# A change to a kernel

A Trainium2 kernel in Tile. Each change is traced through the code before it is run; then its result is given, and at the end why.

## The inputs

From the reference program:

~~~python
D_MODEL = 1024
BATCH = 1
SEQ = 1024
DEPTH = 2
D_MIX = D_MODEL
DN_HEADS = 4
DN_HEAD_DIM = 128
DN_WIDTH = DN_HEADS * DN_HEAD_DIM
DN_CONV = 4
CHUNK = 64
SC_WIDTH = D_MIX - DN_WIDTH
SC_GROUPS = 4
SC_GROUP_DIM = SC_WIDTH // SC_GROUPS
SC_CONV = 3
D_FF = ((8 * D_MODEL + 3 * 256 - 1) // (3 * 256)) * 256
W_IN_COLS = 4 * DN_WIDTH + 2 * DN_HEADS + 3 * SC_WIDTH
EPS = 1e-6
kernel_name = 'hybrid_gdn_shortconv_swiglu'
_drawn_inputs = setup_inputs
def setup_inputs(seed: int = 0) -> dict:
    key = jax.random.key(seed)
    ks = jax.random.split(key, 16)
    f32 = jnp.float32
    def nrm(k, shape, scale):
        return jax.random.normal(k, shape, f32) * scale
    def gain(k, shape):
        return 1.0 + 0.02 * jax.random.normal(k, shape, f32)
    x = nrm(ks[0], (BATCH, SEQ, D_MODEL), 1.0)
    norm1_g = gain(ks[1], (DEPTH, D_MODEL))
    w_in = nrm(ks[2], (DEPTH, D_MODEL, W_IN_COLS), D_MODEL ** -0.5)
    dn_conv_w = nrm(ks[3], (DEPTH, DN_CONV, 3 * DN_WIDTH), DN_CONV ** -0.5)
    dn_a_log = jnp.log(jax.random.uniform(ks[4], (DEPTH, DN_HEADS), f32, 1.0, 16.0))
    dt = jnp.exp(jax.random.uniform(ks[5], (DEPTH, DN_HEADS), f32, math.log(1e-3), math.log(1e-1)))
    dn_dt_bias = dt + jnp.log(-jnp.expm1(-dt))
    dn_norm_g = gain(ks[6], (DEPTH, DN_HEAD_DIM))
    sc_conv_w = nrm(ks[7], (DEPTH, SC_CONV, SC_WIDTH), SC_CONV ** -0.5)
    sc_norm_g = gain(ks[8], (DEPTH, SC_WIDTH))
    w_out = nrm(ks[9], (DEPTH, D_MIX, D_MODEL), D_MIX ** -0.5)
    norm2_g = gain(ks[10], (DEPTH, D_MODEL))
    ffn_w_gate = nrm(ks[11], (DEPTH, D_MODEL, D_FF), D_MODEL ** -0.5)
    ffn_w_up = nrm(ks[12], (DEPTH, D_MODEL, D_FF), D_MODEL ** -0.5)
    ffn_w_down = nrm(ks[13], (DEPTH, D_FF, D_MODEL), D_FF ** -0.5)
    final_norm_g = gain(ks[14], (D_MODEL,))
    return {'x': x, 'norm1_g': norm1_g, 'w_in': w_in, 'dn_conv_w': dn_conv_w,
            'dn_a_log': dn_a_log, 'dn_dt_bias': dn_dt_bias, 'dn_norm_g': dn_norm_g,
            'sc_conv_w': sc_conv_w, 'sc_norm_g': sc_norm_g, 'w_out': w_out,
            'norm2_g': norm2_g, 'ffn_w_gate': ffn_w_gate, 'ffn_w_up': ffn_w_up,
            'ffn_w_down': ffn_w_down, 'final_norm_g': final_norm_g}
def setup_inputs(seed=0):
    import zlib
    import numpy as np
    out = dict(_drawn_inputs(seed))
    spreads = {}
    factors = {'dn_norm_g': 5.197, 'sc_norm_g': 3.296, 'norm2_g': 3.07, 'final_norm_g': 2.871}
    for name, (base, spread) in spreads.items():
        noise = np.random.default_rng([zlib.crc32(name.encode()), seed]).standard_normal(out[name].shape)
        drawn = base * np.exp(spread * noise) if base else spread * noise
        out[name] = __import__('jax').numpy.asarray(drawn.astype(out[name].dtype))
    for name, factor in factors.items():
        out[name] = (out[name] * factor).astype(out[name].dtype)
    return out
~~~

## The kernel

This version passes the check below. Parts that the changes do not touch are left out, as marked.

~~~python
from contextlib import ExitStack
import concourse.bass as bass
import concourse.tile as tile
from concourse import mybir
from concourse.masks import make_identity
from concourse._compat import with_exitstack
F32 = mybir.dt.float32
F32R = mybir.dt.float32r
I32 = mybir.dt.int32
AF = mybir.ActivationFunctionType
ALU = mybir.AluOpType
AX = mybir.AxisListType
PSUM = bass.MemoryType.PSUM
DRAM = bass.MemoryType.DRAM
P = 128
T = 1024
D = 1024
KD = D // P
HALF = 512
NH = 4
NC = T // P
DFF = 2816
# ... lines 23 to 34 stand in the diff
GJ = 3
NG = 3
def dram_ap(t, offset, dims):
    a = t[:]
    return bass.AP(a.tensor, a.offset + offset, dims)
@with_exitstack
def tile_hybrid(ctx, tc, x, norm1_g, w_in, dn_conv_w, dn_a_log, dn_dt_bias, dn_norm_g,
                sc_conv_w, sc_norm_g, w_out, norm2_g, ffn_w_gate, ffn_w_up, ffn_w_down,
                final_norm_g, out):
    nc = tc.nc
    V, S, G, PE = nc.vector, nc.scalar, nc.gpsimd, nc.tensor
    dma = nc.sync.dma_start
    DEPTH = norm1_g.shape[0]
    const = ctx.enter_context(tc.tile_pool(name="const", bufs=1))
    ring = ctx.enter_context(tc.tile_pool(name="ring", bufs=4))
    hpool = ctx.enter_context(tc.tile_pool(name="hpool", bufs=NHB))
    wp = ctx.enter_context(tc.tile_pool(name="wp", bufs=1))
# ... lines 52 to 58 stand in the diff
        if tag == "h":
            return hpool.tile([P, HALF], dt, tag=tag, name=name)
        if tag == "pre":
            t = prep_.tile([P, 16 + HALF], dt, tag=tag, name=name)
            return t[0:shape[0], 0:shape[-1]] if len(shape) == 2 else t[:, 0:HALF].rearrange("p (c i) -> p c i", i=shape[-1])
        return wp.tile(list(shape), dt, tag=tag, bufs=SB[tag], name=name)
    def ps_(tag, name, shape=(P, HALF)):
        return pp.tile(list(shape), F32, tag=tag, bufs=PS[tag], name=name)
    dram = ctx.enter_context(tc.tile_pool(name="dram", bufs=1, space=DRAM))
    ident = const.tile([P, P], F32, name="ident")
    make_identity(nc, ident)
    ones1 = const.tile([P, 1], F32, name="ones1")
    G.memset(ones1, 1.0)
    tri = const.tile([P, P], F32, name="tri")
    G.memset(tri, 1.0)
    G.affine_select(out=tri, in_=tri, compare_op=ALU.is_ge, fill=0.0, base=0,
                    pattern=[[1, P]], channel_multiplier=-1)
# ... lines 76 to 81 left out
    def c_norm1(l, k):
        return cst1[:, l * 8 + k:l * 8 + k + 1]
# ... lines 84 to 95 left out
    xd = dram.tile([P, KD, T], F32, name="xd")
# ... lines 97 to 110 left out
    def rsqrt(xin, shape, name, stream):
# ... lines 112 to 124 left out
        V.scalar_tensor_tensor(y, t, 1.5 * c, y, ALU.add, ALU.mult)
        return y
    def split_w(view, name, kd=KD, w=P, eng=None, tags=None):
        raw = ring.tile([P, kd, w], F32, tag="raw", bufs=3, name=f"raw_{name}")
        dma(raw, view)
        return split_raw(raw, name, eng, tags)
    def split_raw(raw, name, eng=None, tags=None):
        if tags:
            hi, lo = [sb(t, f"{p}_{name}", list(raw.shape), F32R) for t, p in zip(tags, ("hi", "lo"))]
        else:
            hi = ring.tile(list(raw.shape), F32R, tag="whi", bufs=3, name=f"hi_{name}")
            lo = ring.tile(list(raw.shape), F32R, tag="wlo", bufs=3, name=f"lo_{name}")
# ... lines 137 to 147 stand in the diff
        m = sm.tile([P, 4], F32, tag="rr", bufs=2, name=f"rr_{name}")
        V.tensor_scalar(m, ssq, 1.0 / D, EPS, ALU.mult, ALU.add)
        y = sm.tile([P, 4], F32, tag="rowr", bufs=4, name=f"rowr_{name}")
        V.tensor_copy(y, rsqrt(m, [P, 4], name, stream))
        return y
    def make_h(xs, r, gain, bc, name):
        for c in range(4):
            PE.matmul(bc[:, c * P:(c + 1) * P], lhsT=r[:, c:c + 1].broadcast_to([P, P]), rhs=ident,
                      start=True, stop=True)
        res = []
        for k in range(KD):
            hi, lo = hpair(name, k)
            t = sb("z", f"ht_{name}_{k}")
            V.scalar_tensor_tensor(t, xs(k), gain(k), bc, ALU.mult, ALU.mult)
            S.copy(hi, t)
            (G if k % 2 else V).tensor_tensor(lo, t, hi.bitcast(F32), ALU.subtract)
            res.append((hi, lo))
# ... lines 165 to 171 stand in the diff
        key = (l, name)
        if key not in pre_w:
            pre_w[key] = split_w(w_in[l][:, c0:c0 + w].rearrange("(k p) c -> p k c", p=P), name, w=w)
        return pre_w.pop(key)
    def w_in_early(l):
# ... lines 177 to 183 stand in the diff
        def split():
            both = sm.tile([P, KD, 16], F32R, tag="w_ba", bufs=1, name=f"w_ba{l}")
            S.copy(both[:, :, 0:8], raw)
            G.tensor_tensor(both[:, :, 8:16], raw, both[:, :, 0:8].bitcast(F32), ALU.subtract)
            pre_w[l, "ba"] = both
            for t, name, eng in raws:
                pre_w[l, name] = split_raw(t, name, eng)
        return split
    st1 = sb("rr0", "st1", (n_st1, P))
# ... lines 193 to 199 stand in the diff
    dma(st1[0:DEPTH * 8, :], norm1_g.rearrange("l (k p) -> (l k) p", p=P))
    dma(st1[DEPTH * 8:DEPTH * 16, :], norm2_g.rearrange("l (k p) -> (l k) p", p=P))
    dma(st1[DEPTH * 16:, :], dn_conv_w.rearrange("l j (c p) -> (l j c) p", p=P))
    dma(st2[0:DEPTH, :], dn_norm_g)
    dma(st2[DEPTH:DEPTH * 13, :], sc_conv_w.rearrange("l j (c p) -> (l j c) p", p=P))
    dma(st2[DEPTH * 13:DEPTH * 17, :], sc_norm_g.rearrange("l (c p) -> (l c) p", p=P))
    dma(st2[DEPTH * 17:, :], final_norm_g.rearrange("(k p) -> k p", p=P))
    dma(alog, bass.AP(dn_a_log.tensor, dn_a_log.offset, [[0, P], [NH, DEPTH], [1, NH]]))
    dma(dtb, bass.AP(dn_dt_bias.tensor, dn_dt_bias.offset, [[0, P], [NH, DEPTH], [1, NH]]))
    xp = [[None, None] for _ in range(4)]
    for c in range(4):
        for kk in range(2):
            xp[c][kk] = sb(("k", "q")[kk], f"xp_{c}_{kk}")
            dma(xp[c][kk], x[0, HALF + c * P:HALF + (c + 1) * P, kk * HALF:(kk + 1) * HALF])
# ... lines 214 to 227 stand in the diff
    for st, cst, n in ((st1, cst1, n_st1), (st2, cst2, n_st2)):
        ps = ps_("aux", "cps")
        PE.transpose(ps[:, :n], st, ident[:n, :n])
        V.tensor_copy(cst, ps[:, :n])
    split_early()
# ... lines 233 to 254 stand in the diff
    for t in yd + wd:
        dma(full_ap(t), zero)
    for l in range(DEPTH):
        if True:
            w_l = w_in[l]
            hs = [h0, h1]
            sh4 = [P, 4, P]
            def aux(name, shape=(P, HALF)):
                return ps_("aux", name, shape)
            def fx(name, shape=(P, HALF)):
                return ps_("fx", name, shape)
            def bank(tag):
                return lambda name, shape: ps_(tag, name, shape)
            def wcols(c0, n=P):
                return w_l[:, c0:c0 + n].rearrange("(k p) c -> p k c", p=P)
            beta = sm.tile([P, NC, NH], F32, tag="beta", name=f"beta{l}", bufs=1)
            gcum = sm.tile([P, NC, NH], F32, tag="gcum", name=f"gcum{l}", bufs=1)
            neta = sm.tile([P, NC, NH], F32, tag="neta", name=f"neta{l}", bufs=1)
            ngl = sm.tile([P, NC, NH], F32, tag="ngl", name=f"ngl{l}", bufs=1)
            def ba():
# ... lines 275 to 291 left out
                def st(tag):
                    return sm.tile(sh, F32, tag=f"ba_{tag}", bufs=1, name=f"{tag}{nm}")
# ... lines 294 to 298 left out
                y, w, s, s2, p_ = st("y"), st("w"), st("s"), st("e"), st("p")
# ... lines 300 to 307 left out
                for n in (13, 11, 9, 7, 5, 3, 1):
                    V.tensor_tensor(p_, p_, s2, ALU.mult)
                    V.tensor_scalar(p_, p_, 2.0 / n, None, ALU.add)
                V.tensor_tensor(p_, p_, s, ALU.mult)
                V.scalar_tensor_tensor(y, y, 0.0, p_, ALU.max, ALU.add)
                V.scalar_tensor_tensor(y, y, -1.0, alog[:, l:l + 1, :].broadcast_to(sh), ALU.mult, ALU.mult)
                gps = fx(f"gps{nm}")
                PE.matmul(gps[:, :32], lhsT=tri, rhs=y.rearrange("p c h -> p (c h)"), start=True, stop=True)
                V.tensor_copy(gcum, gps[:, :32].rearrange("p (c h) -> p c h", h=NH))
                gtp = fx(f"gtp{nm}", (32, HALF))
                PE.transpose(gtp[:, :P], gcum.rearrange("p c h -> p (c h)"), ident)
                grow = sm.tile([32, P], F32, tag="grow", bufs=1, name=f"grow{nm}")
                V.tensor_copy(grow, gtp[:, :P])
                dma(gd[:], grow)
# ... lines 322 to 330 stand in the diff
                if key not in halos:
                    halos[key] = sm.tile([P, 3], F32, tag=f"halo{key}", bufs=1, name=f"halo{key}_{l}")
                return halos[key]
            def conv_silu(ps, chan, key, half, dst, name):
                halo = halo_of(key)
                pre = sb("pre", f"pre_{name}", (P, 3 + HALF))
                if half == 0:
                    G.memset(pre[:, 0:3], 0.0)
                else:
                    V.tensor_copy(pre[:, 0:3], halo)
                S.copy(pre[:, 3:], ps)
                y = sb("y", f"y_{name}")
                S.activation(y, ps, AF.Copy, scale=c_conv(l, 3, chan))
                if half == 0:
                    V.tensor_copy(halo, pre[:, HALF:HALF + 3])
                for j in range(3):
                    V.scalar_tensor_tensor(y, pre[:, j:j + HALF], c_conv(l, j, chan), y, ALU.mult, ALU.add)
                th = pre[:, 0:HALF]
                S.activation(th, y, AF.Tanh, scale=0.5)
                V.scalar_tensor_tensor(dst, th, 1.0, y, ALU.add, ALU.mult)
            units = {}
            kvq_w = {}
            def kvq(hd, half, ty):
                c0, ch = {"k": (512, 4), "q": (0, 0), "v": (1024, 8)}[ty]
                if (hd, ty) not in kvq_w:
# ... lines 356 to 362 stand in the diff
                sq = sb("sqp", f"sq{nm}", sh4)
                for c in range(4):
                    S.activation(sq[:, c, :], ps[:, c, :], AF.Square, accum_out=dst[:, c:c + 1])
            def transposed(src, nm, bank):
                t = bank(nm, sh4)
                for c in range(4):
                    PE.transpose(t[:, c, :], src[:, c * P:(c + 1) * P], ident)
# ... lines 370 to 398 stand in the diff
                row = sb("row", f"row_{nm}", sh4)
# ... lines 400 to 432 stand in the diff
                ub = sb("ub", f"ub_{l}_{g}", (np_, B, B))
                yb = sb("yb", f"yb_{l}_{g}", (np_, B, B))
                tb = sb("tb", f"tb_{l}_{g}", (np_, B * B // 4))
                for i in range(4):
                    dma(ub[i * 4 * NB:(i + 1) * 4 * NB], diag_ap(ud[i]))
                G.memset(yb, 0.0)
                G.affine_select(out=yb, in_=yb, compare_op=ALU.not_equal, fill=1.0, base=0,
                                pattern=[[1, B], [-1, B]], channel_multiplier=0)
                for j in range(B - 1):
                    r_, n = j + 1, B - 1 - j
                    t = tb[:, :r_ * n].rearrange("p (r n) -> p r n", n=n)
                    V.tensor_tensor(t, yb[:, :r_, j:j + 1].broadcast_to([np_, r_, n]),
# ... lines 445 to 451 left out
            def merge(hd, half, slot):
                nm = f"{l}_{hd}_{half}"
                U = units[hd, half]["U"]
                Y = sb("Y", f"Y_{nm}", sh4)
                X = sb("X", f"X_{nm}", (P, 4, 64))
                dma(X[0:64], dram_ap(wd[slot], 0, [[128, 64], [USZ, 4], [1, 64]]))
                dma(X[64:96, :, 0:32], dram_ap(wd[slot], 64 * 129, [[128, 32], [USZ, 4], [1, 32]]))
                dma(Y, full_ap(yd[slot]))
                rp = aux(f"rp32_{nm}", (P, 4, 32))
                for c in range(4):
                    for o in (0, 64):
                        i0, i1 = slice(o, o + 32), slice(o + 32, o + 64)
                        PE.matmul(rp[i1, c, :], lhsT=U[i0, c, i1], rhs=X[i0, c, 0:32], start=True, stop=True)
# ... lines 465 to 470 stand in the diff
                        i0, i1 = slice(o, o + 32), slice(o + 32, o + 64)
                        PE.matmul(yp[i0, 0, c, :], lhsT=R[i1, c, :], rhs=Y[i1, c, i1], start=True, stop=True)
                    PE.matmul(yp[32:64, 1, c, :], lhsT=Y[32:64, c, 32:64], rhs=R[32:64, c, :],
                              start=True, stop=True)
# ... lines 475 to 485 stand in the diff
                V.tensor_copy(Y[0:64, :, 64:], yp[0:64])
                units[hd, half]["Y"] = Y
            state = {}
# ... lines 489 to 527 stand in the diff
                    sumsq(op[hd], mo[:, i * 4:i * 4 + 4], f"o_{nm}_{i}")
                    V.tensor_tensor(mo[:, i * 4:i * 4 + 4], mo[:, i * 4:i * 4 + 4], units[hd, half]["s2"][:, h4], ALU.mult)
                V.tensor_scalar(mo, mo, 1.0 / P, EPS, ALU.mult, ALU.add)
                ro = rsqrt(mo, [P, 8], f"ro{nm}", "o")
                for i, hd in enumerate(hds):
                    V.scalar_tensor_tensor(mo[:, i * 4:i * 4 + 4], units[hd, half]["s"][:, h4], 0.5, ro[:, i * 4:i * 4 + 4],
                                           ALU.mult, ALU.mult)
                    on = sb("v2", f"on_{nm}_{i}", sh4)
# ... lines 536 to 541 stand in the diff
                th = sb("pre", f"th_{nm}")
                S.activation(th, ps, AF.Tanh, scale=0.5)
# ... lines 544 to 553 stand in the diff
            def sconv(g):
                w = [split_w(wcols(c0 + g * P), f"{t}sc{l}_{g}") for t, c0 in (("c", 2568), ("h", 3080), ("b", 2056))]
                for half in range(2):
                    nm = f"sc{l}_{g}_{half}"
                    pre = sb("pre", f"pre_{nm}", (P, 3 + HALF))
                    halo = halo_of(f"s{g}")
                    if half == 0:
                        G.memset(pre[:, 0:2], 0.0)
                    else:
                        V.tensor_copy(pre[:, 0:2], halo[:, 0:2])
                    m = pre[:, 2:2 + HALF]
                    S.copy(m, proj(w[0], half, f"c{nm}"))
                    V.tensor_tensor(m, proj(w[1], half, f"h{nm}"), m, ALU.mult)
                    if half == 0:
                        V.tensor_copy(halo[:, 0:2], pre[:, HALF:HALF + 2])
                    y = sb("y", f"y_{nm}")
                    S.activation(y, m, AF.Copy, scale=c_sconv(l, 2, g))
                    for j in range(2):
# ... lines 572 to 578 stand in the diff
                V.tensor_scalar(m, m, 1.0 / P, EPS, ALU.mult, ALU.add)
                r = rsqrt(m, [P, 32], f"r_{nm}", "s")
                rp = fx(f"rt_{nm}", (32, HALF))
                PE.transpose(rp[:, :P], r, ident)
# ... lines 583 to 632 stand in the diff
                if d == 0:
                    S.activation(acc[0], src, AF.Square)
                    return
                sq = sb("z", f"sq_{name}")
                S.activation(sq, src, AF.Square)
                if d + 1 < KD:
                    V.tensor_tensor(acc[0], acc[0], sq, ALU.add)
                else:
                    acc.append(sq)
            def psx(name, shape=(P, HALF)):
                return ps_("fx", name, shape)
# ... lines 644 to 649 left out
            def split(src, tags, name, eng=V):
                res = []
                for tag, p in zip(tags, ("hi", "lo")):
                    nm = f"{p}_{name}"
                    res.append(hpool.tile([P, HALF], F32R, tag="h", name=nm) if tag == "h"
# ... lines 655 to 658 left out
            B = {q: [] for q in QORD}
            cnt = [0, 0, 0]
            class Weights:
# ... lines 662 to 666 left out
                def load(self, i):
                    self.m.append(ring.tile([P, 2 * self.nj, P], F32, tag="raw", bufs=3, name=f"m{i}_{self.name}"))
                    dma(self.m[i], self.view(i))
                def split(self, src, n, qs):
                    hi = ring.tile([P, n * self.nj, P], F32R, tag="whi", bufs=3, name=f"hi{qs[0]}_{self.name}")
                    lo = ring.tile([P, n * self.nj, P], F32R, tag="wlo", bufs=3, name=f"lo{qs[0]}_{self.name}")
# ... lines 673 to 680 left out
                def parts(self):
                    self.load(1)
                    m = self.m
                    s = sb(("yb", "ub")[cnt[0] % 2], f"s_{self.name}", (P, 2 * self.nj, P))
# ... lines 685 to 687 left out
                    s1, s2 = [s.rearrange("p (j s) c -> p s j c", s=2)[:, i] for i in range(2)]
# ... lines 689 to 730 left out
                            V.tensor_tensor(self.u2, ps["P7"], self.u2, ALU.add)
# ... lines 732 to 748 left out
            for half in range(2):
                nm = f"{l}_{half}"
                for i, k in enumerate(korder):
                    oh, ol = hpair(f"o{nm}", i)
                    ot = sb("q", f"ot_{nm}_{k}")
                    dma(ot, od[k][half][:])
                    if k >= 4:
                        rb = sb("kdec", f"rb_{nm}_{k}")
# ... lines 757 to 774 left out
                acc = [sb("pre", f"acc2_{nm}")]
# ... lines 776 to 815 left out
                        t2 = sb(("pre", "y")[j % 2], f"t2_{l}_{j}")
# ... lines 817 to 835 left out
                    G.tensor_tensor(st["P7"], b22, b12, ALU.subtract)
                    G.tensor_tensor(st["P4"], b21, st["P6"], ALU.subtract)
# ... lines 838 to 872 left out
            xT = [[None] * KD, [None] * KD]
# ... lines 874 to 916 left out
            def end(half, acc):
                nonlocal h0, h1
                r = stats(acc[half], f"n1_{l + 1}_{half}")
                if not last_layer:
# ... lines 921 to 928 left out
                    else:
                        h1 = h
                    return
                for c in range(4):
                    ts_ = slice(half * HALF + c * P, half * HALF + (c + 1) * P)
                    tl = slice(c * P, (c + 1) * P)
                    xt = ring.tile([P, D], F32, tag="raw", bufs=3, name=f"xo_{half}_{c}")
# ... lines 936 to 953 left out
            acc = [[sb("pre", f"acc1_{l}_{h}")] for h in range(2)]
# ... lines 955 to 970 left out
def kernel(**inputs):
# ... lines 972 to 977 left out
    arrays, args = {}, []
    for name in _INS:
        a = _np.ascontiguousarray(inputs[name])
        arrays[f"in_{name}_dram"] = a
        args.append(nc.dram_tensor(f"in_{name}_dram", a.shape, _mybir.dt.from_np(a.dtype), kind="ExternalInput").ap())
    for i, (shape, dtype) in enumerate(_OUTS):
        dt = _mybir.dt.from_np(_np.dtype(dtype))
        args.append(nc.dram_tensor(f"out_{i}_dram", shape, dt, kind="ExternalOutput").ap())
# ... lines 986 to 990 left out
~~~

## The check

Each version is built for the chip and then run in the instruction-level simulator with its race detector on. The run must end, and the outputs must be finite and agree with the reference within bounds. A version can fail by a data race, a semaphore race, a deadlock, NaN or inf, wrong values, a read of memory that it has not written, or a refusal by the build. The simulator fills memory that was never written with NaN and refuses most reads of bytes that still belong to an earlier tile. Tile gives a tile its slot at its first write; tiles of one tag take their slots in the order in which the code first writes them, while other ready work may be reordered; a deadlock over slots is found when the kernel is built. The race detector takes semaphore waits and drains, with what follows from them, as order. Queue order serves between TensorE's matmuls and transposes, except in the row-tile case below; on another engine it does not order a compute instruction's write after an earlier compute instruction's read, whatever the distance. It also counts as data races, when nothing orders them, two engines on one PSUM bank and 32-partition quadrant, reads included; two matmuls from different row tiles of one tiling mode into one bank and quadrant; and two Pool instructions in which different Q7 cores both read or both write the same 16 partitions, the cores being counted from each operand's start partition. A wait on an engine's compute instruction covers its earlier compute instructions. Most reads of SBUF or PSUM bytes last written under another tensor's name are refused, padding included.

## Change 1, to the kernel above

~~~diff
--- before.py
+++ after.py
@@ -23,12 +23,13 @@
 NF = DFF // P
 EPS = 1e-6
 BASE = 32
+LAG, TOK_LAG, SC_LAG, INV_LAG, GATE_LAG = 6, 36, 30, 110, 10
 NHB = 32
 QORD = ("P1", "P6", "P5", "P2", "P7", "P3", "P4")
 ADDS = {"P1": (0,), "P6": (), "P5": (1, 3), "P2": (0,), "P7": (2, 3), "P3": (1,), "P4": (2,)}
 BANKS = ("ch0", "ch1", "o0", "o1", "mm", "mm", "aux", "fx")
 BT = {"P1": [("h", "h")] * 4, "P2": [("h", "h")] * 4, "P6": [("h", "h")] * 4, "P5": [("h", "h")] * 4,
-      "P7": [("k", "q")] * 4, "P3": [("kdec", "v2")] * 4, "P4": [("U", "Y"), ("U", "Y"), ("row", "A"), ("v", "A")]}
+      "P7": [("k", "q")] * 4, "P3": [("kdec", "v2")] * 4, "P4": [("U", "Y"), ("U", "Y"), ("row", "A"), ("row", "A")]}
 BT2 = {"P1": [("h", "h")] * 3, "P5": [("h", "h")] * 3, "P2": [("h", "h")] * 3, "P6": [("h", "h")] * 3,
        "P7": [("k", "q")] * 3, "P3": [("kdec", "v2")] * 3, "P4": [("k", "q"), ("kdec", "v2"), ("h", "h")]}
 STG = ("pre", "h", "pre", "h", "pre", "h")
@@ -52,7 +53,7 @@
     prep_ = ctx.enter_context(tc.tile_pool(name="prep", bufs=3))
     sm = ctx.enter_context(tc.tile_pool(name="sm", bufs=2))
     pp = ctx.enter_context(tc.tile_pool(name="pp", bufs=1, space=PSUM))
-    SB = {"y": 2, "z": 4, "k": 4, "v": 1, "q": 4, "row": 1, "eta": 1, "sqp": 1, "kdec": 4, "v2": 4, "U": 4, "A": 4,
+    SB = {"y": 2, "z": 4, "k": 4, "q": 4, "row": 2, "eta": 1, "sqp": 1, "kdec": 4, "v2": 4, "U": 4, "A": 4,
           "Y": 4, "ub": 1, "yb": 1, "tb": 1, "X": 1, "R": 2, "rr0": 1, "rr1": 1, "vn0": 1, "vn1": 1, "St": 6}
     PS = {"mm": 2, "fx": 1, "aux": 1, "ch0": 1, "ch1": 1, "o0": 1, "o1": 1}
     def sb(tag, name, shape=(P, HALF), dt=F32):
@@ -137,11 +138,13 @@
         S.copy(hi, raw)
         (eng or V).tensor_tensor(lo, raw, hi.bitcast(F32), ALU.subtract)
         return hi, lo
-    def mm3(ps, w, m, n):
+    last_mm = [None]
+    def mm3(ps, w, m, n, tick=None):
         for k in range(n):
-            PE.matmul(ps, lhsT=w(k)[0], rhs=m(k)[0], start=k == 0, stop=False)
-            PE.matmul(ps, lhsT=w(k)[0], rhs=m(k)[1], start=False, stop=False)
-            PE.matmul(ps, lhsT=w(k)[1], rhs=m(k)[0], start=False, stop=k == n - 1)
+            for i, j in ((0, 0), (0, 1), (1, 0)):
+                last_mm[0] = PE.matmul(ps, lhsT=w(k)[i], rhs=m(k)[j], start=k + i + j == 0, stop=k + i == n).ins
+                if tick:
+                    tick()
     def hpair(name, k):
         return [hpool.tile([P, HALF], F32R, tag="h", name=f"h{p}_{name}_{k}") for p in ("hi", "lo")]
     def row_r(ssq, name, stream="n"):
@@ -165,7 +168,7 @@
         return res
     def wsl(w):
         return lambda k: (w[0][:, k, :], w[1][:, k, :])
-    XT0 = ["U"] * 4 + ["row", "eta", "v", "sqp"]
+    XT0 = ["U"] * 4 + ["row", "eta", "row", "sqp"]
     XT1 = ["Y"] * 4 + ["A"] * 4
     pre_w = {}
     def w_in_tile(l, c0, name, w=P):
@@ -177,7 +180,7 @@
         raw = sm.tile([P, KD, 8], F32, tag="ba_raw", bufs=1, name=f"raw_ba{l}")
         dma(raw, w_in[l][:, 2048:2056].rearrange("(k p) c -> p k c", p=P))
         raws = []
-        for c0, name, eng in ((512, f"k{l}_0", G), (0, f"q{l}_0", G)):
+        for c0, name, eng in ((512, f"k{l}_0", G), (0, f"q{l}_0", G), (1024, f"v{l}_0", G)):
             t = ring.tile([P, KD, P], F32, tag="raw", bufs=3, name=f"raw_{name}")
             dma(t, w_in[l][:, c0:c0 + P].rearrange("(k p) c -> p k c", p=P))
             raws.append((t, name, eng))
@@ -193,7 +196,8 @@
     st2 = sb("rr1", "st2", (n_st2, P))
     xts = []
     for c in range(4):
-        xt = ring.tile([P, D], F32, tag="raw", bufs=3, name=f"xt_{c}") if c < 3 else sb("ub", f"xt_{c}", (P, D))
+        xt = sb(("ub", "yb")[c], f"xt_{c}", (P, D)) if c < 2 else \
+            ring.tile([P, D], F32, tag=("whi", "wlo")[c - 2], bufs=3, name=f"xt_{c}")
         dma(xt, x[0, c * P:(c + 1) * P, :])
         xts.append(xt)
     split_early = w_in_early(0)
@@ -214,14 +218,17 @@
     XTB = ("ch0", "ch1", "o0", "o1")
     xT = [[sb(XT0[k], f"xT0_{k}") for k in range(KD)], [sb(XT1[k], f"xT1_{k}") for k in range(KD)]]
     ss = sm.tile([P, 4], F32, tag="ss0", name="ss0")
+    s2x = sm.tile([P, 4, 2], F32, tag="ss1", bufs=1, name="ss1_0")
     for c, xt in enumerate(xts):
-        sq = sb("yb", f"sq0_{c}", (P, D))
-        S.activation(sq, xt, AF.Square, accum_out=ss[:, c:c + 1])
+        for kk in range(2):
+            sq = sb("v2", f"sq0_{c}_{kk}")
+            S.activation(sq, xt[:, kk * HALF:(kk + 1) * HALF], AF.Square, accum_out=s2x[:, c, kk:kk + 1])
         for kk in range(2):
             ps = ps_(XTB[(c * 2 + kk) % 4], f"xtp_{c}_{kk}", (P, 4, P))
             for k in range(4):
                 PE.transpose(ps[:, k, :], xt[:, (kk * 4 + k) * P:(kk * 4 + k + 1) * P], ident)
             if c == 3 and kk == 0:
+                V.tensor_tensor(ss, s2x[:, :, 0], s2x[:, :, 1], ALU.add)
                 r = row_r(ss, "n1_0_0")
             for k in range(4):
                 V.tensor_copy(xT[0][kk * 4 + k][:, c * P:(c + 1) * P], ps[:, k, :])
@@ -233,22 +240,25 @@
     h0 = make_h(lambda k: xT[0][k], r, lambda k: c_norm1(0, k), ps_("fx", "bc_n1_0_0"), "n1_0_0")
     for k in range(KD):
         dma(xd[:, k, 0:HALF], xT[0][k])
-    s2x = sm.tile([P, 4, 2], F32, tag="ss1", bufs=1, name="ss1_1")
-    for c in range(4):
-        for kk in range(2):
-            sq = sb("z", f"sq1_{c}_{kk}")
-            S.activation(sq, xp[c][kk], AF.Square, accum_out=s2x[:, c, kk:kk + 1])
-            ps = ps_(XTB[(c * 2 + kk) % 4], f"xtp1_{c}_{kk}", (P, 4, P))
-            for k in range(4):
-                PE.transpose(ps[:, k, :], xp[c][kk][:, k * P:(k + 1) * P], ident)
-            for k in range(4):
-                S.copy(xT[1][kk * 4 + k][:, c * P:(c + 1) * P], ps[:, k, :])
-    ss = sm.tile([P, 4], F32, tag="ss0", name="ss0_1")
-    V.tensor_tensor(ss, s2x[:, :, 0], s2x[:, :, 1], ALU.add)
-    r = row_r(ss, "n1_0_1")
-    h1 = make_h(lambda k: xT[1][k], r, lambda k: c_norm1(0, k), ps_("fx", "bc_n1_0_1"), "n1_0_1")
-    for k in range(KD):
-        dma(xd[:, k, HALF:], xT[1][k])
+    def x_half1():
+        s2x = sm.tile([P, 4, 2], F32, tag="ss1", bufs=1, name="ss1_1")
+        for c in range(4):
+            for kk in range(2):
+                sq = sb("v2", f"sq1_{c}_{kk}")
+                S.activation(sq, xp[c][kk], AF.Square, accum_out=s2x[:, c, kk:kk + 1])
+                ps = ps_(XTB[(c * 2 + kk) % 4], f"xtp1_{c}_{kk}", (P, 4, P))
+                for k in range(4):
+                    PE.transpose(ps[:, k, :], xp[c][kk][:, k * P:(k + 1) * P], ident)
+                for k in range(4):
+                    S.copy(xT[1][kk * 4 + k][:, c * P:(c + 1) * P], ps[:, k, :])
+        ss = sm.tile([P, 4], F32, tag="ss0", name="ss0_1")
+        V.tensor_tensor(ss, s2x[:, :, 0], s2x[:, :, 1], ALU.add)
+        r = row_r(ss, "n1_0_1")
+        h = make_h(lambda k: xT[1][k], r, lambda k: c_norm1(0, k), ps_("fx", "bc_n1_0_1"), "n1_0_1")
+        for k in range(KD):
+            dma(xd[:, k, HALF:], xT[1][k])
+        return h
+    h1 = None
     S.activation(alog, alog, AF.Exp)
     zero = sb("kdec", "zero", (P, 4, P))
     G.memset(zero, 0.0)
@@ -322,9 +332,26 @@
                 V.tensor_scalar(ngl, gcum, -1.0, None, ALU.mult)
                 S.activation(neta, gcum, AF.Exp)
                 V.tensor_scalar(neta, neta, -1.0, None, ALU.mult)
+            jobs = []
+            def spawn(gen, lag=0):
+                jobs.append([lag, gen])
+            def move(job):
+                with tc.issue_after(last_mm[0]):
+                    try:
+                        job[0] = next(job[1])
+                    except StopIteration:
+                        jobs.remove(job)
+            def tick():
+                for job in list(jobs):
+                    job[0] -= 1
+                    if job[0] <= 0:
+                        move(job)
+            def drain():
+                while jobs:
+                    move(min(jobs, key=lambda j: j[0]))
             def proj(w, half, name):
                 ps = ps_("mm", f"ps_{name}")
-                mm3(ps, wsl(w), lambda k: hs[half][k], KD)
+                mm3(ps, wsl(w), lambda k: hs[half][k], KD, tick)
                 return ps
             halos = {}
             def halo_of(key):
@@ -356,7 +383,7 @@
                     kvq_w[hd, ty] = w_in_tile(l, c0 + hd * P, f"{ty}{l}_{hd}")
                 nm = f"{ty}{l}_{hd}_{half}"
                 ps = proj(kvq_w[hd, ty], half, nm)
-                dst = sb(ty, f"{ty}T_{nm}")
+                dst = sb({"v": "z"}.get(ty, ty), f"{ty}T_{nm}")
                 conv_silu(ps, ch + hd, f"c{ty}{hd}", half, dst, nm)
                 units.setdefault((hd, half), {})[ty] = dst
             def sumsq(ps, dst, nm):
@@ -370,29 +397,38 @@
                 return t
             def s8(tag, nm, bufs=2, n=8):
                 return sm.tile([P, n], F32, tag=f"d_{tag}", bufs=bufs, name=f"{tag}_{nm}")
+            def key_tok(hd, half):
+                nm = f"{l}_{hd}_{half}"
+                u, ss = units[hd, half], stat(hd)["ss"]
+                ktok = transposed(u["k"], f"ktok_{nm}", aux)
+                u["kdec"] = sb("kdec", f"kdec_{nm}", sh4)
+                S.copy(u["kdec"], ktok)
+                sumsq(ktok, ss[:, half * 4:half * 4 + 4], f"k_{nm}")
+            def query_tok(hd, half):
+                nm = f"{l}_{hd}_{half}"
+                qtok = transposed(units[hd, half]["q"], f"qtok_{nm}", fx)
+                sumsq(qtok, stat(hd)["ss"][:, 8 + half * 4:12 + half * 4], f"q_{nm}")
+            stats_of = {}
+            def stat(hd):
+                if hd not in stats_of:
+                    nm = f"{l}_{hd}"
+                    stats_of[hd] = {"ss": s8("ss", nm, 2, 16), "gl": s8("gl", nm, 3)}
+                return stats_of[hd]
             def head_stats(hd):
-                nm = f"{l}_{hd}"
-                ss = s8("ss", nm, 2, 16)
-                for half in range(2):
-                    u = units[hd, half]
-                    ktok = transposed(u["k"], f"ktok_{nm}_{half}", aux)
-                    u["kdec"] = sb("kdec", f"kdec_{nm}_{half}", sh4)
-                    S.copy(u["kdec"], ktok)
-                    sumsq(ktok, ss[:, half * 4:half * 4 + 4], f"k_{nm}_{half}")
-                    qtok = transposed(u["q"], f"qtok_{nm}_{half}", bank("ch0"))
-                    sumsq(qtok, ss[:, 8 + half * 4:12 + half * 4], f"q_{nm}_{half}")
+                nm, d = f"{l}_{hd}", stat(hd)
+                ss = d["ss"]
                 V.tensor_scalar(ss, ss, 4 * EPS, None, ALU.add)
                 r = rsqrt(ss, [P, 16], f"r_{nm}", "kq")
                 irk, c2, s_, s2_ = s8("irk", nm), s8("c2", nm), s8("s", nm, 3), s8("s2", nm, 3)
-                V.tensor_tensor(irk, ss[:, 0:8], r[:, 0:8], ALU.mult)
                 V.tensor_tensor(c2, beta[:, :, hd], r[:, 0:8], ALU.mult)
                 V.tensor_tensor(c2, c2, r[:, 0:8], ALU.mult)
+                V.tensor_tensor(irk, ss[:, 0:8], r[:, 0:8], ALU.mult)
                 V.tensor_scalar(s_, r[:, 8:16], 128.0 ** -0.5, None, ALU.mult)
                 V.tensor_tensor(s2_, s_, s_, ALU.mult)
-                gl = s8("gl", nm, 3)
+                d.update(irk=irk, c2=c2, s=s_, s2=s2_)
                 for half in range(2):
-                    units[hd, half].update(irk=irk, c2=c2, s=s_, s2=s2_, gl=gl)
-            def prep(hd, half, slot):
+                    units[hd, half].update(d)
+            def decay(hd, half):
                 nm = f"{l}_{hd}_{half}"
                 u = units[hd, half]
                 h4 = slice(half * 4, half * 4 + 4)
@@ -400,33 +436,43 @@
                 dma(row, dram_ap(gd, (half * 16 + hd) * P, [[0, P], [NH * P, 4], [1, P]]))
                 eta = sb("eta", f"eta_{nm}", sh4)
                 S.activation(eta, row, AF.Exp)
-                V.tensor_copy(u["gl"][:, h4], eta[:, :, P - 1])
-                kd = s8("kd", nm, 2, 4)
+                V.tensor_copy(stat(hd)["gl"][:, h4], eta[:, :, P - 1])
+                kd = s8("kd", nm, 4, 4)
                 V.tensor_tensor(kd, row[:, :, P - 1], gcum[:, h4, hd], ALU.subtract)
                 S.activation(kd, kd, AF.Exp)
-                c2 = u["c2"][:, h4]
-                V.tensor_tensor(kd, kd, c2, ALU.mult)
                 G.affine_select(out=row, in_=row, compare_op=ALU.is_ge, fill=-1e30, base=0,
                                 pattern=[[0, 4], [1, P]], channel_multiplier=-1)
                 for c in range(4):
                     S.activation(row[:, c, :], row[:, c, :], AF.Exp, bias=ngl[:, half * 4 + c, hd:hd + 1])
-                G.tensor_tensor(row, row, c2.unsqueeze(2).broadcast_to(sh4), ALU.mult)
-                V.tensor_tensor(u["kdec"], u["kdec"], kd.unsqueeze(2).broadcast_to(sh4), ALU.mult)
-                vtok = transposed(u["v"], f"vtok_{nm}", bank("ch1"))
-                v2 = sb("v2", f"v2_{nm}", sh4)
-                V.scalar_tensor_tensor(v2, vtok, 0.5, u["irk"][:, h4].unsqueeze(2).broadcast_to(sh4),
-                                       ALU.mult, ALU.mult)
+                u.update(row=row, eta=eta, kd=kd)
+            def gram(hd, half, slot):
+                nm = f"{l}_{hd}_{half}"
+                u = units[hd, half]
+                h4 = slice(half * 4, half * 4 + 4)
+                row, c2 = u["row"], u["c2"][:, h4]
+                V.tensor_tensor(row, row, c2.unsqueeze(2).broadcast_to(sh4), ALU.mult)
                 U = sb("U", f"U_{nm}", sh4)
                 A = sb("A", f"A_{nm}", sh4)
                 for src, dst in (("k", U), ("q", A)):
-                    gp = ps_({"k": "o0", "q": "o1"}[src], f"g{src}_{nm}", sh4)
+                    gp = ps_({"k": "aux", "q": "fx"}[src], f"g{src}_{nm}", sh4)
                     for c in range(4):
                         cs = slice(c * P, (c + 1) * P)
                         PE.matmul(gp[:, c, :], lhsT=u["k"][:, cs], rhs=u[src][:, cs], start=True, stop=True)
                     V.tensor_tensor(dst, gp, row, ALU.mult)
-                G.tensor_tensor(u["q"], u["q"], eta.rearrange("p c i -> p (c i)"), ALU.mult)
                 dma(full_ap(ud[slot]), U)
-                u.update(U=U, A=A, v2=v2)
+                G.tensor_tensor(u["q"], u["q"], u["eta"].rearrange("p c i -> p (c i)"), ALU.mult)
+                V.tensor_tensor(u["kd"], u["kd"], c2, ALU.mult)
+                V.tensor_tensor(u["kdec"], u["kdec"], u["kd"].unsqueeze(2).broadcast_to(sh4), ALU.mult)
+                u.update(U=U, A=A)
+            def value_tok(hd, half):
+                nm = f"{l}_{hd}_{half}"
+                u = units[hd, half]
+                h4 = slice(half * 4, half * 4 + 4)
+                vtok = transposed(u["v"], f"vtok_{nm}", aux)
+                v2 = sb("v2", f"v2_{nm}", sh4)
+                V.scalar_tensor_tensor(v2, vtok, 0.5, u["irk"][:, h4].unsqueeze(2).broadcast_to(sh4),
+                                       ALU.mult, ALU.mult)
+                u["v2"] = v2
             def invert(g):
                 B = BASE
                 np_ = 4 * 4 * NB
@@ -465,6 +511,7 @@
                 R = sb("R", f"R32_{nm}", (P, 4, 32))
                 for o in (32, 96):
                     S.activation(R[o:o + 32], rp[o:o + 32], AF.Copy, scale=-1.0)
+                yield LAG
                 yp = aux(f"yp32_{nm}", (P, 2, 4, 32))
                 for c in range(4):
                     for o in (0, 64):
@@ -475,11 +522,13 @@
                 V.tensor_copy(X[32:64, :, 0:32], yp[32:64, 1, :, :])
                 for o in (0, 64):
                     V.tensor_copy(Y[o:o + 32, :, o + 32:o + 64], yp[o:o + 32, 0, :, :])
+                yield LAG
                 rp = aux(f"rp64_{nm}", (P, 4, 64))
                 for c in range(4):
                     PE.matmul(rp[64:, c, :], lhsT=U[0:64, c, 64:], rhs=X[0:64, c, :], start=True, stop=True)
                 R = sb("R", f"R64_{nm}", (P, 4, 64))
                 S.activation(R[64:], rp[64:], AF.Copy, scale=-1.0)
+                yield LAG
                 yp = aux(f"yp64_{nm}", (P, 4, 64))
                 for c in range(4):
                     PE.matmul(yp[0:64, c, :], lhsT=R[64:, c, :], rhs=Y[64:, c, 64:], start=True, stop=True)
@@ -489,39 +538,47 @@
             def chain(g, half):
                 hds = (2 * g, 2 * g + 1)
                 op = {hd: ps_(f"o{hd % 2}", f"op_{l}_{hd}_{half}", sh4) for hd in hds}
+                def chp(hd, n, c):
+                    return ps_(f"ch{hd % 2}", f"{n}_{l}_{hd}_{half}_{c}", (P, P))
                 for c in range(4):
                     first = half == 0 and c == 0
                     last = half == 1 and c == 3
                     cs = slice(c * P, (c + 1) * P)
+                    rr, vn = {}, {}
                     for hd in hds:
-                        u, nm, St = units[hd, half], f"{l}_{hd}_{half}_{c}", state.get(hd)
-                        def chp(n):
-                            return ps_(f"ch{hd % 2}", f"{n}_{nm}", (P, P))
+                        u = units[hd, half]
                         if first:
-                            rr = u["v2"][:, c, :]
-                        else:
-                            cp = chp("kS")
-                            PE.matmul(cp, lhsT=u["k"][:, cs], rhs=St, start=True, stop=True)
-                            rr = sb(f"rr{hd % 2}", f"rr_{nm}", (P, P))
-                            V.scalar_tensor_tensor(rr, cp, neta[:, half * 4 + c, hd:hd + 1], u["v2"][:, c, :],
-                                                   ALU.mult, ALU.add)
-                        cp = chp("TR")
-                        PE.matmul(cp, lhsT=u["Y"][:, c, :], rhs=rr, start=True, stop=True)
-                        vn = sb(f"vn{hd % 2}", f"vn_{nm}", (P, P))
-                        S.copy(vn, cp)
+                            rr[hd] = u["v2"][:, c, :]
+                            continue
+                        cp = chp(hd, "kS", c)
+                        PE.matmul(cp, lhsT=u["k"][:, cs], rhs=state[hd], start=True, stop=True)
+                        rr[hd] = sb(f"rr{hd % 2}", f"rr_{l}_{hd}_{half}_{c}", (P, P))
+                        V.scalar_tensor_tensor(rr[hd], cp, neta[:, half * 4 + c, hd:hd + 1], u["v2"][:, c, :],
+                                               ALU.mult, ALU.add)
+                        PE.matmul(op[hd][:, c, :], lhsT=u["q"][:, cs], rhs=state[hd], start=True, stop=False)
+                    if not first:
+                        yield LAG
+                    for hd in hds:
+                        cp = chp(hd, "TR", c)
+                        PE.matmul(cp, lhsT=units[hd, half]["Y"][:, c, :], rhs=rr[hd], start=True, stop=True)
+                        vn[hd] = sb(f"vn{hd % 2}", f"vn_{l}_{hd}_{half}_{c}", (P, P))
+                        S.copy(vn[hd], cp)
+                    yield LAG
+                    for hd in hds:
+                        u = units[hd, half]
                         if not last:
-                            cp = chp("SU")
-                            PE.matmul(cp, lhsT=u["kdec"][:, c, :], rhs=vn, start=True, stop=True)
-                            Sn = sb("St", f"S_{nm}", (P, P))
+                            cp = chp(hd, "SU", c)
+                            PE.matmul(cp, lhsT=u["kdec"][:, c, :], rhs=vn[hd], start=True, stop=True)
+                            Sn = sb("St", f"S_{l}_{hd}_{half}_{c}", (P, P))
                             if first:
                                 V.tensor_copy(Sn, cp)
                             else:
-                                V.scalar_tensor_tensor(Sn, St, u["gl"][:, half * 4 + c:half * 4 + c + 1], cp,
+                                V.scalar_tensor_tensor(Sn, state[hd], u["gl"][:, half * 4 + c:half * 4 + c + 1], cp,
                                                        ALU.mult, ALU.add)
                             state[hd] = Sn
-                        if not first:
-                            PE.matmul(op[hd][:, c, :], lhsT=u["q"][:, cs], rhs=St, start=True, stop=False)
-                        PE.matmul(op[hd][:, c, :], lhsT=u["A"][:, c, :], rhs=vn, start=first, stop=True)
+                        PE.matmul(op[hd][:, c, :], lhsT=u["A"][:, c, :], rhs=vn[hd], start=first, stop=True)
+                    if not last:
+                        yield LAG
                 nm, h4 = f"{l}_{g}_{half}", slice(half * 4, half * 4 + 4)
                 mo = s8("mo", nm)
                 for i, hd in enumerate(hds):
@@ -536,6 +593,9 @@
                     for c in range(4):
                         S.activation(on[:, c, :], op[hd][:, c, :], AF.Copy, scale=mo[:, i * 4 + c:i * 4 + c + 1])
                     units[hd, half]["on"] = on
+                yield GATE_LAG
+                for hd in hds:
+                    gate(hd, half)
             def zproj(hd, half, w):
                 nm = f"z{l}_{hd}_{half}"
                 ps = proj(w, half, nm)
@@ -544,10 +604,14 @@
                 z = sb("z", f"z_{nm}")
                 V.scalar_tensor_tensor(z, th, 1.0, ps, ALU.add, ALU.mult)
                 units[hd, half]["z"] = z
+                gate(hd, half)
             def gate(hd, half):
                 u = units[hd, half]
+                if "on" not in u or "z" not in u or "gated" in u:
+                    return
+                u["gated"] = True
                 z = u["z"]
-                ot = transposed(u["on"].rearrange("p c i -> p (c i)"), f"ot_{l}_{hd}_{half}", bank(f"ch{hd % 2}"))
+                ot = transposed(u["on"].rearrange("p c i -> p (c i)"), f"ot_{l}_{hd}_{half}", aux)
                 V.tensor_tensor(z, ot.rearrange("p c i -> p (c i)"), z, ALU.mult)
                 dma(od[hd][half][:], z)
             sc_m = sm.tile([P, 4, NC], F32, tag="s_m", bufs=1, name=f"m_sc{l}")
@@ -572,7 +636,10 @@
                         V.scalar_tensor_tensor(y, pre[:, j:j + HALF], c_sconv(l, j, g), y, ALU.mult, ALU.add)
                     V.tensor_tensor(y, proj(w[2], half, f"b{nm}"), y, ALU.mult)
                     dma(od[4 + g][half][:], y)
-                    sumsq(transposed(y, f"sp_{nm}", fx), sc_m[:, g, half * 4:half * 4 + 4], f"_{nm}")
+                    def stats_job(y=y, half=half, nm=nm):
+                        sumsq(transposed(y, f"sp_{nm}", fx), sc_m[:, g, half * 4:half * 4 + 4], f"_{nm}")
+                        yield from ()
+                    spawn(stats_job(), SC_LAG)
             def sc_norm():
                 nm = f"sc{l}"
                 m = sc_m.rearrange("p g c -> p (g c)")
@@ -583,50 +650,61 @@
                 rrow = sm.tile([32, P], F32, tag="grow", bufs=1, name=f"rrow_{nm}")
                 V.tensor_copy(rrow, rp[:, :P])
                 dma(rd[:], rrow)
-            for g in range(2):
-                slots = {}
-                for hd in (2 * g, 2 * g + 1):
-                    if hd == 0:
-                        for ty in "kqv":
-                            kvq(hd, 0, ty)
+            def call(fn, *args):
+                fn(*args)
+                yield from ()
+            def head(hd, group):
+                order = [(ty, half) for half in range(2) for ty in "kqv"] if hd == 0 else \
+                    [(ty, half) for ty in "kqv" for half in range(2)]
+                for ty, half in order:
+                    if hd == 0 and (ty, half) == ("k", 1):
+                        if l == 0:
+                            hs[1] = x_half1()
                         ba()
-                        for ty in "kq":
-                            kvq(hd, 1, ty)
-                    else:
-                        for ty in "kq":
-                            for half in range(2):
-                                kvq(hd, half, ty)
+                        decay(0, 0)
+                    if ty == "v" and hd + half > 0:
+                        decay(hd, half)
+                    kvq(hd, half, ty)
+                    if ty == "k":
+                        spawn(call(key_tok, hd, half), TOK_LAG)
+                    elif ty == "q":
+                        spawn(call(query_tok, hd, half), TOK_LAG)
+                def finish():
                     head_stats(hd)
+                    yield 12
                     for half in range(2):
-                        if (hd, half) != (0, 0):
-                            kvq(hd, half, "v")
-                        slots[hd, half] = len(slots)
-                        prep(hd, half, slots[hd, half])
+                        gram(hd, half, (hd % 2) * 2 + half)
+                        value_tok(hd, half)
+                        yield 24
+                    if group is not None:
+                        spawn(group, 0)
+                spawn(finish(), TOK_LAG)
+            def group(g):
+                yield 12
                 invert(g)
+                yield INV_LAG
                 for half in range(2):
                     for hd in (2 * g, 2 * g + 1):
-                        merge(hd, half, slots[hd, half])
+                        yield from merge(hd, half, (hd % 2) * 2 + half)
+                    yield LAG
+                    yield from chain(g, half)
+            head(0, None)
+            head(1, group(0))
+            for hd in range(2):
+                w = split_w(wcols(1536 + hd * P), f"z{l}_{hd}")
                 for half in range(2):
-                    chain(g, half)
-                if g == 0:
-                    for hd in range(2):
-                        w = split_w(wcols(1536 + hd * P), f"z{l}_{hd}")
-                        for half in range(2):
-                            zproj(hd, half, w)
-                    for half in range(2):
-                        for hd in range(2):
-                            gate(hd, half)
-                    sconv(0)
+                    zproj(hd, half, w)
+            sconv(0)
+            head(2, None)
+            head(3, group(1))
             for g in range(1, 4):
                 sconv(g)
-            sc_norm()
+            spawn(call(sc_norm), SC_LAG + 12)
             w = [split_w(wcols(1536 + hd * P), f"z{l}_{hd}") for hd in (2, 3)]
             for half in range(2):
                 for i in range(2):
                     zproj(2 + i, half, w[i])
-            for half in range(2):
-                for i in range(2):
-                    gate(2 + i, half)
+            drain()
         if True:
             last_layer = l + 1 == DEPTH
             def accum_sq(acc, src, d, name):
~~~

### Trace

1. Hunks in order.
- Lag constants; the `BT` entry `("v","A")` becomes `("row","A")`; tag `v` goes and `row` gets 2 buffers.
- `mm3` takes a tick callback and keeps `last_mm`.
- `XT0` uses `row` twice. `w_in_early` adds a third raw tile. `xts` move to `ub`, `yb`, `whi`, `wlo`, and squares to `v2`.
- The half 1 transposes become `x_half1`.
- A job list is added: `spawn`, `move`, `tick`, `drain`.
- `v` goes to tag `z`. `head_stats` and `prep` become `key_tok`, `query_tok`, `decay`, `gram`, `value_tok`; Gram banks move from `o0`/`o1` to `aux`/`fx`.
- `merge` and `chain` become generators, `gate` is conditional and in `aux`, and the head loop is rewritten.

2. `mm3` flags. `start=k + i + j == 0` holds only for the first matmul. `stop=k + i == n` needs k=n-1, i=1, the last. For n=8 that is 24 ticks. Jobs run inside an open group, but write `aux`, `fx`, `ch`, `o`, never `mm`. By the Trainium skill's PSUM page a first matmul clears bits only in its own bank, so the open sum survives.

3. `xt` tiles. `(P, D)` fp32 is 4096 bytes, as are a 32x32 `ub` tile and a [P,8,128] `whi`. `split_early()` is traced after the transposes; its third `whi` and `wlo` wait only for `xt_2` and `xt_3`. `ss` is written by the add of `s2x`, whose eight columns all come from `accum_out` before c=3, kk=0.

4. Does `x_half1` come too late? `xp` fills all four `k` and four `q` slots, and `kvq(0,0,"k")` writes a fifth `k` tile before `x_half1` is traced. That write waits for `xp_0_0`, read by a Square into `v2` and transposes into `ch0`. Neither needs kT. The k and q convolutions hold both `y` slots meanwhile, so the v one stalls, and `z` tiles of `make_h` stand behind vT. The reads that free `xp` use neither `y` nor `z`, and `xT[1]` lies in free `Y` and `A`. Other ready work may pass, so no cycle. `hs[1] = x_half1()` precedes `ba()` and every half 1 projection.

5. `eta` has one buffer. `decay(0,1)` writes it before `gram(0,0)`, its last reader, is traced. `gram(0,0)` needs row(0,0), `c2` and eta(0,0), none of which depends on eta(0,1). The write waits and goes on. `row` has two: row(1,0) is traced 96 ticks into head 1, `gram(0,0)` at 48. No cycle.

6. The main suspicion: `issue_after` ties a job's PE work to a matmul already traced, while that matmul may wait for a slot the job frees. With tick 0 at the end of head 1, `finish(1)` moves at 36, 48, 72, 96. `group(0)` starts at 97, `invert` at 109, `merge` at 219 with 18 ticks per head, `chain(0,0)` at 261. Chunk 3's kS runs at 309, TR at 315, SU at 321, norms at 327, gate at 337. Half 1 merges from 337, chains from 379, has its last kS at 433, its last step at 445 and its gate at 455.

7. The main stream: four `zproj` end at 96, `sconv(0)` at 240, then head 2 gives k 264, 288, q 312, 336, v 360, 384, and head 3 k 408, 432, q 456, 480, v 504, 528.
- kT(2,0) needs a `k` slot; k(0,0) and k(1,0) are last read at 309. The anchor is a matmul of q(2,0), whose `mm` bank is freed by the copy and `y` activation of k(2,0). Those need no `k` slot, so the anchor runs.
- Both `y` slots are held by k(2,0) and k(2,1), but stalling starts only at v(2,0), after 336. 309 is in time, and the pair frees two slots in `k` and in `q`.
- k(3,0) and k(3,1) wait for 433, the first matmul of q(3,0); stalling would start at 480. No cycle.

8. `z`: vT(1,0) and vT(1,1) are read by `value_tok` at 48 and 72; z tiles are traced at 24, 48, 72, 96. v(2,0) at 360 takes a slot freed by the gate at 337, v(3,0) at 504 the one that vT(2,0) leaves at 432. In group 1 `zproj` itself calls `gate`, and `"gated"` prevents a second run.

9. `kdec`: `key_tok(2,0)` is traced at 300 and holds `aux` until kdec(0,0) is free, at SU 321. The chain from 300 to 321 uses only `ch` and `o`; the next `aux` user of that job is the gate at 337. kdec of half 1 is last read at 427, needed at 444. This closes too.

10. `v2` and small tiles. `on` takes `v2` slots freed at 309; v2(2,0) comes at 432, `on` of half 1 at 445 after 433, v2(2,1) at 456. `gl` has three buffers: gl(3) is first written about 480, gl(0) last read at 427. `U` is needed at 432, freed by 255; `A` is freed at 321.

11. Chain accumulation. The q-by-state matmul opens a region of `op` in the kS step and A adds in the SU step. Within one bank the next chunk's `start=True` is traced after A, so its clearing of bits hits a finished region; both are TensorE work whose queue order serves. `state[hd]` is replaced after both of its PE reads, and Sn is a new tile of six.

12. Data order. `query_tok` is traced before `gram` scales q by eta: for head 0 the last q is 24 ticks ahead of `finish`, with the same lag. kd reads row column P-1 before `affine_select`. DRAM slots `(hd % 2) * 2 + half` give 0 to 3 as before; `ud[0]` is rewritten at 432, after its read at 109.

13. `stats_job` keeps `y` for 30 ticks; half 1's `y` comes 48 ticks later, and head 2's second `y` at 288 follows the job at 270. `g` is local to one `sconv` call. `sc_norm` at 42 follows the last statistics at 30; the last projections give 96 ticks.

14. Operands: each vector instruction has at most one PSUM input, for example `V.tensor_tensor(dst, gp, row, ALU.mult)`. Pool touches only SBUF. `row` gains what `v` frees; `kd` grows by two small tiles. The third raw tile fills `raw`; where layer 1's early loads stand among the FFN loads is left out, so nothing is concluded there.

15. Forecast. No certain fault was met. The riskiest access is the write of kT(2,0) into a slot that chain(0,0) still reads; it closes by kS of chunk 3 being anchored to a q(2,0) matmul, ahead of the stall. The remaining risk is a slot deadlock, chiefly around the third `raw` tile. A pass is expected.

Verdict before the run: it passes the check (chance of passing: 76 in 100).

### Result

The version passed the check. It also gave the right result on a Trainium2 chip.

## Why change 1 passed

A near version deadlocked:

~~~text
DeadlockException: Deadlock detected!
Tile yb_0_1_3349 (needed by I-3355, InstMemset from kernel.py::484) is waiting for a slot of tag 'yb' of pool 'wp' (bufs=1); all of that tag's slots are held by yb_0_0_1653.
Tile pre_k0_0_1_904 (needed by I-905, InstTensorCopy from kernel.py::367) is waiting for a slot of tag 'pre' of pool 'prep' (bufs=3); all of that tag's slots are held by pre_k0_0_0_486, pre_q0_0_0_524, pre_v0_0_0_591.
Tile kT_k0_0_0_484 (needed by I-496, InstTensorScalarPtr from kernel.py::377) is waiting for a slot of tag 'k' of pool 'wp' (bufs=4); all of that tag's slots are held by xp_0_0_221, xp_1_0_225, xp_2_0_229, xp_3_0_233.
[cut]
~~~

From that version to this one:

~~~diff
--- before.py
+++ after.py
@@ -222,5 +222,5 @@
     for c, xt in enumerate(xts):
         for kk in range(2):
-            sq = sb("z", f"sq0_{c}_{kk}")
+            sq = sb("v2", f"sq0_{c}_{kk}")
             S.activation(sq, xt[:, kk * HALF:(kk + 1) * HALF], AF.Square, accum_out=s2x[:, c, kk:kk + 1])
         for kk in range(2):
@@ -245,5 +245,5 @@
         for c in range(4):
             for kk in range(2):
-                sq = sb("z", f"sq1_{c}_{kk}")
+                sq = sb("v2", f"sq1_{c}_{kk}")
                 S.activation(sq, xp[c][kk], AF.Square, accum_out=s2x[:, c, kk:kk + 1])
                 ps = ps_(XTB[(c * 2 + kk) % 4], f"xtp1_{c}_{kk}", (P, 4, P))
@@ -662,5 +662,6 @@
                             hs[1] = x_half1()
                         ba()
-                    if ty == "v":
+                        decay(0, 0)
+                    if ty == "v" and hd + half > 0:
                         decay(hd, half)
                     kvq(hd, half, ty)
@@ -699,10 +700,9 @@
             for g in range(1, 4):
                 sconv(g)
+            spawn(call(sc_norm), SC_LAG + 12)
             w = [split_w(wcols(1536 + hd * P), f"z{l}_{hd}") for hd in (2, 3)]
             for half in range(2):
                 for i in range(2):
                     zproj(2 + i, half, w[i])
-                    if half + i == 0:
-                        sc_norm()
             drain()
         if True:
~~~

The fragile place is the half 1 input load. The eight `xp` tiles fill all four `k` and all four `q` slots, and head 0 traces kT, qT and vT of half 0 before `x_half1`. So kT cannot be written until `xp_0_0` is read.

That reader now writes `sq = sb("v2", f"sq1_{c}_{kk}")`. No `v2` tile before it waits for kT.

The near version wrote the square to tag `z`. Tile first-writes tiles of one tag in code order, so the square stood behind vT, which also has tag `z`. vT needs a `y` slot. Both are held by the k and q convolutions until kT and qT are written, and those wait for `xp`. The cycle is closed. The diff's other two changes, `decay(0, 0)` behind `ba()` and `sc_norm` behind the last statistics, mend reads traced ahead of their writes; neither touches the reads that free `xp`.

The message shows two ends: `kT_k0_0_0_484` waiting on the four `xp` tiles, and `pre_k0_0_1_904` behind the k, q and v tiles of half 0. The `z` and `y` links are not in the printed part; they follow from the code. The `yb` line is likely downstream.

The deciding rule, first writes in code order per tag, is Tile's and not a fact of the chip.

The trace in hindsight. The forecast was right. Step 4 decided it: it names the full `k` and `q` slots, the stalled v convolution, "a Square into `v2`", and that "`z` tiles of `make_h` stand behind vT". It does not say that squares in `z` would deadlock, and step 15 ranks kT(2,0) above this place. The tick counts of steps 5 to 10 recount: 24 per projection, 219, 261, 309, 321, 337, 379, 433, 455. Step 14 leaves layer 1's early loads open because the lines are left out, and step 15's remark on the third `raw` tile is a guess. The passing build settles that doubt and the slot doubts of steps 5 to 10.

To carry over. When a block that frees slots is moved behind new users of those slots in Tile, check each tag that the reads which free them need: an earlier tile of that tag in code order must not itself wait, through any other tag, for the slots being freed.
